# A change to a kernel

A Trainium2 kernel in raw Bass. Each change is traced through the code before it is run; then its result is given, and at the end why.

## The inputs

From the reference program:

~~~python
D_MODEL = 1024
BATCH = 1
SEQ = 256
DEPTH = 1
HEAD_DIM = 64
N_HEADS_MIX = D_MODEL // HEAD_DIM
N_FOX = N_HEADS_MIX // 2
N_MOBA = N_HEADS_MIX - N_FOX
FOX_W = N_FOX * HEAD_DIM
MOBA_W = N_MOBA * HEAD_DIM
IN_COLS = 3 * FOX_W + N_FOX + 3 * MOBA_W
FOX_Q_BLOCK = 128
MOBA_BLOCK = 256
MOBA_TOPK = 3
MOBA_Q_CHUNK = 16
N_BUCKETS = 32
MAX_DISTANCE = 128
N_MEM = 256
N_CROSS_HEADS = 4
CROSS_HEAD_DIM = D_MODEL // N_CROSS_HEADS
N_EXPERTS = 32
TOP_K = 4
D_EXPERT = D_MODEL
SWIGLU_LIMIT = 7.0
SWIGLU_ALPHA = 1.702
EXPERT_BLOCK = 128
DEEPNORM_ALPHA = (2 * DEPTH) ** 0.25
DEEPNORM_BETA = (8 * DEPTH) ** -0.25
LN_EPS = 1e-5
kernel_name = "fox_moba_hymba_deepnorm_moe"
_drawn_inputs = setup_inputs
def setup_inputs(seed: int = 0) -> dict:
    key = jax.random.key(seed)
    ks = jax.random.split(key, 24)
    D, L, F, E = D_MODEL, DEPTH, D_EXPERT, N_EXPERTS
    beta = DEEPNORM_BETA
    def nrm(k, shape, scale):
        return jax.random.normal(k, shape, jnp.float32) * scale
    col_scale = jnp.concatenate([
        jnp.ones((2 * FOX_W,), jnp.float32), jnp.full((FOX_W,), beta, jnp.float32),
        jnp.ones((N_FOX + 2 * MOBA_W,), jnp.float32), jnp.full((MOBA_W,), beta, jnp.float32)])
    return {
        "x": nrm(ks[0], (BATCH, SEQ, D), 1.0),
        "mem": nrm(ks[1], (BATCH, N_MEM, D), 1.0),
        "w_in": nrm(ks[2], (L, D, IN_COLS), D ** -0.5) * col_scale,
        "b_forget": 3.0 + nrm(ks[3], (L, N_FOX), 1.0),
        "w_mix_out": nrm(ks[4], (L, D, D), beta * D ** -0.5),
        "rel_bias": nrm(ks[5], (N_BUCKETS, N_MOBA), 0.5),
        "ln1_g": 1.0 + nrm(ks[6], (L, D), 0.02),
        "ln1_b": nrm(ks[7], (L, D), 0.02),
        "w_cq": nrm(ks[8], (L, D, D), D ** -0.5),
        "w_ck": nrm(ks[9], (L, D, D), D ** -0.5),
        "w_cv": nrm(ks[10], (L, D, D), beta * D ** -0.5),
        "w_co": nrm(ks[11], (L, D, D), beta * D ** -0.5),
        "ln2_g": 1.0 + nrm(ks[12], (L, D), 0.02),
        "ln2_b": nrm(ks[13], (L, D), 0.02),
        "w_router": nrm(ks[14], (L, D, E), D ** -0.5),
        "b_router": nrm(ks[15], (L, E), 0.01),
        "w_gate_up": nrm(ks[16], (L, E, D, 2 * F), beta * D ** -0.5),
        "b_gate_up": nrm(ks[17], (L, E, 2 * F), 0.01),
        "w_down": nrm(ks[18], (L, E, F, D), beta * F ** -0.5),
        "b_down": nrm(ks[19], (L, E, D), 0.01),
        "ln3_g": 1.0 + nrm(ks[20], (L, D), 0.02),
        "ln3_b": nrm(ks[21], (L, D), 0.02),
    }
def setup_inputs(seed=0):
    import zlib
    import numpy as np
    out = dict(_drawn_inputs(seed))
    spreads = {}
    factors = {'rel_bias': 2.713,
     'b_router': 20.811,
     'b_gate_up': 26.391,
     'b_down': 8.0,
     'ln3_g': 8.725,
     'ln3_b': 8.12}
    for name, (base, spread) in spreads.items():
        noise = np.random.default_rng([zlib.crc32(name.encode()), seed]).standard_normal(out[name].shape)
        drawn = base * np.exp(spread * noise) if base else spread * noise
        out[name] = __import__('jax').numpy.asarray(drawn.astype(out[name].dtype))
    for name, factor in factors.items():
        out[name] = (out[name] * factor).astype(out[name].dtype)
    return out
~~~

## The kernel

This version passes the check below. Parts that the changes do not touch are left out, as marked.

~~~python
import math
from contextlib import ExitStack
import numpy as np
import concourse.bass as bass
from concourse import mybir
P = 128
D = 1024
T = 256
TT = T // P
KD = D // P
HD = 64
NFOX = 8
# ... lines 13 to 27 left out
HALF = 512
CAP = 64
NBUCKETS, MAXDIST = 32, 128
XB = T // CAP - 1
NQ = NE * XB
MAXX = (T * TOPK) // CAP
NSTEP = NE + MAXX + 2
C_ID = 0
C_AID = C_ID + P
C_TRI = C_AID + P
C_ONE = C_TRI + P
# ... lines 39 to 46 left out
C_EPS = C_BLK + 1
C_STK = C_EPS + 1
C_HM = C_STK + NE
NCONST = C_HM + P
BASE_PAIR = 6
# ... lines 52 to 54 left out
CH = 6
GUC = 4
GUJ = KD // GUC
DNJ = KD // (CH - GUC)
SLOT = GUJ * 2 * F
# ... lines 60 to 66 stand in the diff
         (0, 4): 5, (0, 5): 0, (1, 4): 1, (1, 5): 2}
PIECES = [(4, 0, 2), (4, 2, 4), (5, 0, 2), (5, 2, 3), (5, 3, 4)]
# ... lines 69 to 110 left out
def prefix_jobs():
    order = [("xT", j) for j in range(4)]
# ... lines 113 to 141 left out
def hybrid_layer(nc, x, mem, w_in, b_forget, w_mix_out, rel_bias, ln1_g, ln1_b, w_cq, w_ck, w_cv, w_co,
# ... lines 143 to 150 left out
    with ctx:
        ctx.enter_context(nc.allow_non_contiguous_dma("rows of weights, skewed and broadcast rows"))
        def sb(name, shape, dt=f32):
            return ctx.enter_context(nc.sbuf_tensor(name, shape, dt))
        def sem(name):
            return ctx.enter_context(nc.semaphore(name))
        ring = sb("ring", [P, CH, SLOT])
        K = sb("K", [P, NCONST])
        x_nat = sb("x_nat", [P, TT, D])
        reg_a = sb("reg_a", [P, 2048])
# ... lines 161 to 163 left out
        reg_k = sb("reg_k", [P, 2048])
        reg_v = sb("reg_v", [P, TT, D])
        reg_kv = sb("reg_kv", [P, 4096])
        kcT = reg_kv[:, 0:2048].rearrange("p (k m) -> p k m", k=KD)
        vc = reg_kv[:, 2048:4096].rearrange("p (t d) -> p t d", t=2)
# ... lines 169 to 175 stand in the diff
        c8 = sb("c8", [P, 3 * P])
        ccol = sb("ccol", [P, TT, NFOX])
# ... lines 178 to 181 left out
        mv = sb("mv", [P, 3, TT, 2])
        rstd = sb("rstd", [P, 3, TT, 2])
# ... lines 184 to 187 left out
        nmr = sb("nmr", [P, TT])
# ... lines 189 to 203 left out
        GT = sb("GT", [P, TT, NSTEP])
        SEL = sb("SEL", [P, NSTEP])
# ... lines 206 to 218 stand in the diff
        bsel = after[:, 1280:1536].rearrange("p (i c) -> p i c", i=2)
# ... lines 220 to 222 left out
        decay0 = reg_kv[:, 2048:3072].rearrange("p (h s) -> p h s", h=NFOX)
# ... lines 224 to 231 stand in the diff
        qcT = reg_q[:, 0:2048].rearrange("p (i t) -> p i t", i=KD)
        xgT = PT[:, :, :].rearrange("p a b -> p (a b)").rearrange("p (k c) -> p k c", k=KD)
# ... lines 234 to 236 left out
        bdn = after[:, 0:1024]
# ... lines 238 to 249 stand in the diff
        acc = [[bank[4], bank[5]], [bank[6], bank[7]]]
# ... lines 251 to 260 left out
        rel_in = sem("rel_in")
# ... lines 262 to 267 stand in the diff
        t5_stored = sem("t5_stored")
# ... lines 269 to 282 left out
        var_ready = sem("var_ready")
        std_ready = sem("std_ready")
        xhat_ready = sem("xhat_ready")
# ... lines 286 to 294 stand in the diff
        mask_ready = sem("mask_ready")
# ... lines 296 to 298 left out
        tab_done, tab_sb, pos_done, over_done = sem("tab_done"), sem("tab_sb"), sem("pos_done"), sem("over_done")
# ... lines 300 to 307 stand in the diff
        sg_ready = sem("sg_ready")
        bsel_ready = sem("bsel_ready")
        xgTa_done, xgTb_done = sem("xgTa_done"), sem("xgTb_done")
        xgTa_sb, xgTb_sb = sem("xgTa_sb"), sem("xgTb_sb")
        gu_done, gu_read = sem("gu_done"), sem("gu_read")
        g_ready, sig_ready, gs_ready, h_ready = sem("g_ready"), sem("sig_ready"), sem("gs_ready"), sem("h_ready")
        hT_done, hT_sb = sem("hT_done"), sem("hT_sb")
        y_done, y_sb = sem("y_done"), sem("y_sb")
# ... lines 316 to 325 left out
        def wait_filled(eng, name):
            b, n = JOB[name]
            eng.wait_ge(filled[b], n + 1)
        def wait_evacuated(eng, name):
            b, n = JOB[name]
            eng.wait_ge(evacuated[b], n + 1)
# ... lines 332 to 354 left out
        def chunk_source(e, c):
            if c < GUC:
                w = w_gate_up[0][bass.ds(e, 1), c * GUJ * P:(c + 1) * GUJ * P, :]
                return w.rearrange("o (p j) n -> p (o j) n", p=P)
            w = w_down[0][bass.ds(e, 1), (c - GUC) * DNJ * P:(c - GUC + 1) * DNJ * P, :]
            return w.rearrange("o (p j) n -> p (o j) n", p=P)
# ... lines 361 to 367 stand in the diff
        block = ctx.enter_context(nc.Block())
        @block.sync
        def _(sp):
            def load_small(g):
                if g == "qf":
                    sp.dma_start(K[:, 0:P], consts[:, 0:P]).then_inc(ident_in, 16)
                    sp.dma_start(x_nat[:, 0, :], x[0, 0:P, :]).then_inc(x_in[0], 16)
                    w = group_source(g)
                    for k0, k1, arrived in ((0, 2, first_in[0]), (2, 4, first_in[1]), (4, KD, group_in[0])):
                        sp.dma_start(group_tile(g)[:, k0:k1, :], w[:, k0:k1, :]).then_inc(arrived, 16)
# ... lines 378 to 380 left out
                elif g == "kf":
                    sp.dma_start(K[:, P:NCONST], consts[:, P:NCONST]).then_inc(const_in, 16)
                    sp.wait_ge(rel_one, 1)
                    sp.dma_start(rel1[0:NBUCKETS, :], rel_bias).then_inc(rel_in, 16)
                elif g == "vf":
                    sp.dma_start(mem_nat, mem[0].rearrange("(t p) d -> p t d", p=P)).then_inc(mem_in, 16)
                elif g == "vm":
                    for i, v in enumerate((ln1_g, ln1_b, ln2_g, ln2_b)):
# ... lines 389 to 394 stand in the diff
                    continue
# ... lines 396 to 398 left out
            def load_chunk(e, c, n):
                sp.dma_start(slot_tile(n, c), chunk_source(e, c)).then_inc(slot_in[n % NSLOT], 16)
            def load_half(n, j, arrived):
                e, c = OPENING[n]
                half = (GUJ if c < GUC else DNJ) // 2
                rows = slice(j * half, (j + 1) * half)
                sp.dma_start(slot_tile(n, c)[:, rows, :], chunk_source(e, c)[:, rows, :]).then_inc(arrived, 16)
            def wait_opening(n):
                e, c = OPENING[n]
                if e > 1:
                    wait_used(c, e + 1)
                elif c == GUC - 1:
                    sp.wait_ge(gu_done, e + 1)
                elif c == CH - 1:
                    sp.wait_ge(y_done, e + 1)
                else:
                    sp.wait_ge(chunks_used, e * (GUC - 1) + c + 1 if c < GUC else 2 * (GUC - 1) + e + 1)
            def wait_used(c, n):
                if c == GUC - 1:
                    sp.wait_ge(gu_done, n)
                elif c == CH - 1:
                    sp.wait_ge(y_done, n)
# ... lines 421 to 426 stand in the diff
                else:
# ... lines 428 to 463 stand in the diff
                    wait_used(c, e)
                    load_chunk(e, c, c)
            for c in range(GUC):
# ... lines 467 to 476 left out
            for piece, (c, j0, j1) in zip(piece_in, PIECES):
# ... lines 478 to 483 stand in the diff
                sp.wait_ge(y_done, NE)
                with sp.Fori(0, pairs * 2) as m:
                    e = sp.value_load(ctl[0:1, bass.ds(m, 1)], min_val=0, max_val=NE - 1)
                    for c in range(CH):
                        wait_used(c, m + NE)
                        load_chunk(e, c, c)
            for tt in range(TT):
                cols = slice(tt * HALF, (tt + 1) * HALF)
                sp.wait_ge(biased, tt + 1)
                sp.dma_start(out[0, tt * P:(tt + 1) * P, cols], y3[:, tt, cols]).then_inc(stored, 16)
            sp.wait_ge(stored, 16 * TT * 2)
        @block.gpsimd
        def _(pool):
# ... lines 497 to 500 left out
            def normalise(h, wid):
                pool.wait_ge(rsum_ready, h + 1)
                for tt, (a, b) in enumerate(wid):
                    last = nc.gpsimd.tensor_scalar(L[:, h % 4, a:b], L[:, h % 4, a:b],
                                                   rsums[:, h, tt:tt + 1], None, ALU.mult)
                last.then_inc(probs_ready, 1)
            def gain_and_bias(i, dst, tag):
                pool.wait_ge(ln_in[i], 32)
                for tt in range(TT):
# ... lines 510 to 512 left out
                    nc.gpsimd.tensor_tensor(dst[:, tt, :], dst[:, tt, :], lnb[i], ALU.add).then_inc(ln_out, 1)
# ... lines 514 to 517 left out
            nc.gpsimd.tensor_tensor(decay1[:, :, P:T], decay1[:, :, P:T], diagonal, ALU.add).then_inc(decay_ready, 1)
            for h in range(NH):
                normalise(h, [(0, P), (P, 3 * P)])
            gain_and_bias(0, x1, "x1T")
            pool.wait_ge(lncol_in, 64)
            pool.wait_ge(router_in, 32)
            for i in range(2):
                last = nc.gpsimd.tensor_tensor(gbw[:, i, :, :], wr[:, :, :],
# ... lines 526 to 540 stand in the diff
            nc.gpsimd.tensor_tensor(y3[:, 0, cols], y3[:, 0, cols], lng[2][:, cols], ALU.mult).then_inc(gained3_pool, 1)
            pool.wait_ge(gained3_pool, 1)
            nc.gpsimd.tensor_tensor(y3[:, 0, cols], y3[:, 0, cols], lnb[2][:, cols], ALU.add).then_inc(biased_pool, 1)
            cols = slice(0, HALF)
            pool.wait_ge(gained3, 2)
            nc.gpsimd.tensor_tensor(y3[:, 1, cols], y3[:, 1, cols], lnb[2][:, cols], ALU.add).then_inc(biased_pool, 1)
        @block.scalar
        def _(act):
            steps = [0]
            def chain(ins):
# ... lines 551 to 559 stand in the diff
            def two(name):
                return B(name)[:, :].rearrange("p (a t) -> p a t", a=2)
            act.dma_start(x_nat[:, 1, :], x[0, P:2 * P, :]).then_inc(x_in[1], 16)
            for j in (0, 2):
                copy(("xT", j), reg_b[:, 2 * j:2 * j + 2, :], B(("xT", j))[:, :].rearrange("p (a t) -> p a t", a=2))
# ... lines 565 to 600 left out
            for what, *n in MIXER:
# ... lines 602 to 608 left out
                if 0 <= s - 1 < NPAIR:
                    for h in (2 * (s - 1), 2 * (s - 1) + 1):
                        copy(("pt", h), probsT[h % 4], B(("pt", h))[:, 0:3 * P])
                if 0 <= s - 2 < NPAIR:
                    i = s - 2
                    copy(("o", i), oT[:, i, :], B(("o", i))[:, 0:T])
                if s < NPAIR:
# ... lines 616 to 622 stand in the diff
                                     bias=K[:, C_EPS:C_EPS + 1]).then_inc(std_ready, 1)
# ... lines 624 to 636 left out
            nc.scalar.activation(x1[:, 1, HALF:D], x1[:, 1, HALF:D], ACT.Identity, scale=rstd[:, 0, 1, 1:2],
                                 bias=nmr[:, 1:2]).then_inc(xhat_act, 1)
            xT_copy("x1T", 0, 1)
            evac_projection("cv1", 0)
            for what, *n in CROSS:
# ... lines 642 to 647 left out
                if 0 <= s - 1 < NCH:
# ... lines 649 to 651 left out
                    copy(("cpt", h), PT[:, h % 2, :])
                if 0 <= s - 2 < NCH:
# ... lines 654 to 678 stand in the diff
            last.then_inc(gexp_ready, 1)
            nc.scalar.activation(warm[:, 3:4], K[:, C_EPS:C_EPS + 1], ACT.Sigmoid)
            act.wait_ge(moe_zeroed, 1)
# ... lines 682 to 692 stand in the diff
                    nc.scalar.activation(sig, gbuf, ACT.Sigmoid, scale=SW_ALPHA).then_inc(sig_ready, 1)
                    if i == 0:
                        act.wait_ge(sgT_done, p + 1)
                        nc.scalar.activation(SgT[:, :, :], xy_ps[:, :].rearrange("p (i t) -> p i t", i=2),
                                             ACT.Copy).then_inc(sgT_sb, 1)
# ... lines 698 to 701 left out
                    nc.scalar.activation(hT_last if last and i == 1 else hT, tr_ps[:, :], ACT.Copy).then_inc(hT_sb, 1)
# ... lines 703 to 726 left out
            def normalise3(tt, half):
                std(2, tt)
                act.wait_ge(nmr3_ready, tt + 1)
                nc.scalar.activation(y3[:, 0, HALF:D] if tt == 0 else acc[tt][half][:, :], acc[tt][half][:, :], ACT.Identity,
                                     scale=rstd[:, 2, tt, 1:2], bias=nmr[:, tt:tt + 1]).then_inc(xhat3_ready, 1)
            normalise3(0, 1)
            normalise3(1, 0)
            for tt in range(TT):
                cols = slice((1 - tt) * HALF, (2 - tt) * HALF)
# ... lines 736 to 738 left out
        def _(dve):
# ... lines 740 to 744 left out
            def copy(name, dst, src=None):
                wait_filled(dve, name)
                evac(nc.vector.tensor_copy(dst, B(name)[:, :] if src is None else src), name)
# ... lines 748 to 950 left out
            def select(i, step):
                nc.vector.tensor_scalar(bsel[:, i, :], K[:, C_HM:C_HM + P], SEL[:, bass.ds(step, 1)], None,
                                        ALU.mult).then_inc(bsel_ready, 1)
            ranks(0)
            places(S, 0, False, (0,)).then_inc(s_tile0_ready, 1)
            for i in range(2):
# ... lines 957 to 984 stand in the diff
                                                      op0=ALU.mult, op1=ALU.mult, accum_out=gsum[:, tt, 0:1])
            chain(last)
            chain(nc.vector.reciprocal(gsum[:, :, 1], gsum[:, :, 0]))
# ... lines 988 to 993 stand in the diff
                dve.wait_ge(tab_sb, 1)
                chain(nc.vector.tensor_reduce(out=cand[:, 0:1], in_=repT[:, 0, :], op=ALU.max, axis=AX))
                chain(nc.vector.tensor_scalar(repT[:, 0, :], repT[:, 0, :], K[0:NQ, C_BLK:C_BLK + 1], None, ALU.subtract))
                nc.vector.tensor_scalar(cand[:, 1:2], cand[:, 0:1], K[0:NQ, C_BLK:C_BLK + 1], None, ALU.is_gt).then_inc(cand_ready, 1)
# ... lines 998 to 1000 left out
                nc.vector.tensor_scalar(Pq[:, :], K[0:NQ, C_IO32:C_IO32 + MAXX], cand[:, 2:3], cand[:, 1:2],
                                        ALU.is_equal, ALU.mult).then_inc(pq_ready, 1)
# ... lines 1003 to 1009 left out
                nc.vector.tensor_scalar(ctl[:, MAXX:MAXX + 1], ov[0:1, 6 * MAXX:6 * MAXX + 1], 0.5, 0.25,
                                        ALU.mult, ALU.add).then_inc(tables_ready, 1)
                dve.wait_ge(tables_ready, 1)
            for b in range(XB):
# ... lines 1014 to 1020 stand in the diff
                dve.wait_ge(gu_done, n1)
                nc.vector.tensor_scalar(gbuf, banks[0][:, :], LIMIT, None, ALU.min).then_inc(g_ready, 1)
# ... lines 1023 to 1026 left out
                nc.vector.tensor_tensor(gbuf, gbuf, sig, ALU.mult).then_inc(gs_ready, 1)
                dve.wait_ge(gs_ready, n1)
                dve.wait_ge(gu_read, n1)
                nc.vector.scalar_tensor_tensor(out=ubuf, in0=ubuf, scalar=1.0, in1=gbuf,
                                               op0=ALU.add, op1=ALU.mult).then_inc(h_ready, 1)
# ... lines 1032 to 1034 left out
            for i in range(2):
                dve.wait_ge(y_done, i + 1)
                nc.vector.tensor_copy(ysb[:, i, :], xy_ps[:, :]).then_inc(y_sb, 1)
                if i == 0:
                    places(Sg, 1, True).then_inc(sg_ready, 1)
            def pair(p, with_base=False):
                for i in range(2):
# ... lines 1042 to 1047 stand in the diff
                    else:
                        places(Sg, p + 1, True).then_inc(sg_ready, 1)
                    dve.wait_ge(y_done, n1)
                    nc.vector.tensor_copy(ysb[:, i, :], xy_ps[:, :]).then_inc(y_sb, 1)
            with dve.Fori(1, BASE_PAIR) as p:
# ... lines 1053 to 1078 left out
            def gain3(tt, half):
                cols = slice(half * HALF, (half + 1) * HALF)
                nc.vector.scalar_tensor_tensor(out=acc[tt][half][:, :], in0=acc[tt][half][:, :], scalar=mv[:, 2, tt, 0:1],
                                               in1=lng[2][:, cols], op0=ALU.subtract, op1=ALU.mult).then_inc(gained3, 1)
            def scale_and_bias3(tt, half, n):
                cols = slice(half * HALF, (half + 1) * HALF)
# ... lines 1085 to 1102 left out
            cols = slice(0, HALF)
# ... lines 1104 to 1107 left out
        def _(pe):
            mm = nc.tensor.matmul
# ... lines 1110 to 1223 left out
            for what, *item in MIXER:
# ... lines 1225 to 1270 left out
                if s < NPAIR:
# ... lines 1272 to 1281 left out
                    for h, r in zip(heads, rows):
                        fill(mm(B(("qk", h))[:, P:3 * P], qT[r, i, P:T], kT[r, i, :], start=True, stop=True,
                                skip_group_check=True), ("qk", h))
            def normed_arrived(tag):
                def arrived(k):
# ... lines 1287 to 1365 left out
            def rank(tt):
# ... lines 1367 to 1370 left out
                fill(mm(B(name)[:, 0:NE], tri, M[:, tt, :], start=(tt == 0), stop=True), name)
            def gather(half, tiles=range(TT)):
                for tt in tiles:
# ... lines 1374 to 1380 stand in the diff
            tokens_out("co0", 0, ocT, cross_arrived)
# ... lines 1382 to 1390 left out
            transpose_residual(1, 1)
# ... lines 1392 to 1413 stand in the diff
                pe.wait_ge(tab_sb, 1)
                for tt in range(TT):
                    for half in range(2):
                        mm(acc[tt][half][:, :], repT[:, 1, tt * P:(tt + 1) * P], bdn[0:NQ, half * HALF:(half + 1) * HALF],
# ... lines 1418 to 1427 left out
            def scatter(i, opens=False, tiles=range(TT)):
                for tt in tiles:
                    for half in range(2):
                        rows = slice(half * CAP, (half + 1) * CAP)
# ... lines 1432 to 1437 left out
            def biases(n, i, banks=(gate_ps, up_ps), opens=True):
# ... lines 1439 to 1441 left out
                for g, ps in enumerate(banks):
                    rows = slice(g * 2 * NE, (g + 1) * 2 * NE)
                    mm(ps[:, :], bsel[rows, i, :], bgu[rows, :], start=opens, stop=False, skip_group_check=True)
            def chunk(p, i, c, stage):
# ... lines 1446 to 1464 stand in the diff
                    n, loads = c, p * 2 + (i + 1 + RINGED + (1 if c < 1 else 0) - 1)
                pe.wait_ge(slot_in[n % NSLOT], loads * 16)
                return slot_tile(n, c)
            def gate_up(p, i, stage, banks=(gate_ps, up_ps), behind={}, opens=False):
                if i == 0:
                    pe.wait_ge(xgTa_sb, p + 1)
                for k in range(KD):
                    if i == 0 and k == KD // 2:
                        pe.wait_ge(xgTb_sb, p + 1)
# ... lines 1474 to 1476 left out
                    for ps, c0 in zip(banks, (0, F)):
                        for half in range(2):
                            col = c0 + half * HALF
                            last = mm(ps[half * CAP:(half + 1) * CAP, :], xgT[:, k, i * CAP:(i + 1) * CAP],
                                      w[:, j, col:col + HALF], start=(opens and k == 0), stop=(k == KD - 1),
                                      skip_group_check=True)
                    if j == GUJ - 1 and k < KD - 1:
                        last.then_inc(chunks_used, 1)
                        if c in behind:
# ... lines 1486 to 1512 stand in the diff
                for j in range(4):
                    last = nc.tensor.transpose(tr_ps[:, j * P:(j + 1) * P], ubuf[:, j:j + DNJ * (P - 1) + 1:DNJ], ident)
# ... lines 1515 to 1599 left out
            def pair(p, stage, with_base=False):
# ... lines 1601 to 1628 left out
                pe.wait_ge(xgTa_sb, p + 2)
                pe.wait_ge(hT_sb, p * 2 + 2)
                down(p, 1, stage)
                if stage == "further":
                    pe.wait_ge(y_sb, p * 2 + 2)
# ... lines 1634 to 1636 left out
            wait_evacuated(pe, ("rT", 0, 1))
            wait_evacuated(pe, ("rpart", 0))
            rank_of_first_tile()
            pe.wait_ge(bgu_in, 64)
# ... lines 1641 to 1650 stand in the diff
            for p in range(1, OPEN):
                pair(p, "open")
            with pe.Fori(OPEN, BASE_PAIR) as p:
# ... lines 1654 to 1680 left out
~~~

## The check

Each version is built for the chip and then run in the instruction-level simulator with its race detector on. The run must end, and the outputs must be finite and agree with the reference within bounds. A version can fail by a data race, a semaphore race, a deadlock, NaN or inf, wrong values, a read of memory that it has not written, or a refusal by the build. The simulator fills memory that was never written with NaN and refuses most reads of bytes that still belong to an earlier tile.

## Change 1, to the kernel above

~~~diff
--- before.py
+++ after.py
@@ -60,7 +60,8 @@
 ORDER = [4, 0, 1, 5, 6, 7, 8, 2, 3]
 NSLOT = len(ORDER)
 OPEN = 2 * NSLOT // CH
-OPENING = ([(i, c) for i in range(2) for c in range(GUC)] + [(i, c) for i in range(2) for c in range(GUC, CH)]
+OPENING = ([(i, c) for i in range(2) for c in range(GUC) if (i, c) != (0, 0)]
+           + [(i, c) for i in range(2) for c in range(GUC, CH)]
            + [(e, c) for e in range(2, OPEN * 2) for c in range(CH)])
 RINGED = OPEN * 2 * CH // NSLOT - OPEN * 2
 FINAL = {(0, 0): 0, (0, 1): 1, (0, 2): 2, (0, 3): 3, (1, 0): 6, (1, 1): 7, (1, 2): 8, (1, 3): 4,
@@ -169,7 +170,7 @@
         L = sb("L", [P, 4, 512])
         PT = sb("PT", [P, 2, 512])
         NCt = sb("NCt", [P, 2, 3 * P])
-        lncol = sb("lncol", [P, 4, KD])
+        lncol = sb("lncol", [P, 6, KD])
         wf = sb("wf", [P, KD, NE])
         bf = sb("bf", [NFOX, 1])
         rel1 = sb("rel1", [NBUCKETS + 1, NMOBA])
@@ -206,13 +207,13 @@
         cand = sb("cand", [NQ, 4])
         Pq = sb("Pq", [NQ, MAXX])
         ctl = sb("ctl", [1, MAXX + 1], i32)
-        lng = [reg_a[:, 0:1024], x_nat[:, 0, :], x_nat[:, 0, :]]
-        lnb = [reg_a[:, 1024:2048], x_nat[:, 1, :], x_nat[:, 1, :]]
+        lng = [reg_a[:, 0:1024], None, x_nat[:, 0, :]]
+        lnb = [reg_a[:, 1024:2048], None, x_nat[:, 1, :]]
         t5row = L[0:NMOBA, 0, 0:3 * P]
         after = L[:, :, :].rearrange("p a b -> p (a b)")
-        flat_v = reg_v[:, :, :].rearrange("p t d -> p (t d)")
+        flat_a = reg_a[:, :]
         rep = K[:, C_MASK:C_MASK + 384].rearrange("p (j t q) -> p j t q", j=2, t=TT)
-        repT = flat_v[0:NQ, 1536:2048].rearrange("p (j t) -> p j t", j=2)
+        repT = flat_a[0:NQ, 1536:2048].rearrange("p (j t) -> p j t", j=2)
         S = after[:, 1024:1280].rearrange("p (t c) -> p t c", t=TT)
         Sg = reg_k[:, 512:1024].rearrange("p (t c) -> p t c", t=TT)
         SgT = reg_k[:, 0:512].rearrange("p (i t) -> p i t", i=2)
@@ -224,8 +225,8 @@
         t5t = reg_a[:, :].rearrange("p (h s) -> p h s", h=NMOBA)
         t5rev = t5t[:, :, ::-1]
         mem_nat = reg_a[:, :].rearrange("p (t d) -> p t d", t=2)
-        x2 = mem_nat
-        y3 = mem_nat
+        y3 = reg_v
+        diag = x_nat[:, :, :].rearrange("p s (k f) -> p s k f", k=KD)
         qT = reg_q[:, 0:2048].rearrange("p (i t) -> p i t", i=NPAIR)
         probsT = [PT[:, 0, 0:3 * P], PT[:, 1, 0:3 * P], NCt[:, 0, :], NCt[:, 1, :]]
         kT = reg_k[:, :].rearrange("p (i t) -> p i t", i=NH // 2)
@@ -238,12 +239,14 @@
         memT = reg_c
         ocT = reg_k[:, :].rearrange("p (k t) -> p k t", k=KD)
         oT = reg_q[:, 2048:4096].rearrange("p (k t) -> p k t", k=KD)
-        ysb = flat_v[:, 512:1536].rearrange("p (i n) -> p i n", i=2)
+        ysb = flat_a[:, 512:1536].rearrange("p (i n) -> p i n", i=2)
         rT = after[:, 0:1024].rearrange("p (k t) -> p k t", k=KD)
         gbuf = reg_k[:, 1024:1536]
         ubuf = reg_k[:, 1536:2048]
-        sig = reg_v[:, 0, 0:512]
+        sig = flat_a[:, 0:512]
         x1 = reg_v
+        x2hat = reg_v
+        scaled_x2 = (gbuf, sig)
         ident = K[:, C_ID:C_ID + P]
         bank = [ctx.enter_context(nc.psum_tensor(f"bank{b}", [P, HALF], f32)) for b in range(8)]
         gate_ps, up_ps, xy_ps, tr_ps = bank[0], bank[1], bank[2], bank[3]
@@ -262,6 +265,7 @@
         rel_one = sem("rel_one")
         lncol_in = sem("lncol_in")
         ln_in = [sem(f"ln{i}_in") for i in range(3)]
+        lncol2_in = sem("lncol2_in")
         router_in = sem("router_in")
         bgu_in = sem("bgu_in")
         bdn_in = sem("bdn_in")
@@ -286,9 +290,9 @@
         gained = sem("gained")
         ln_out = sem("ln_out")
         gw_ready, gsum_ready = sem("gw_ready"), sem("gsum_ready")
-        nmr_ready, xn_ready, gained2 = sem("nmr_ready"), sem("xn_ready"), sem("gained2")
-        gained2_dve = sem("gained2_dve")
-        x2_pool, x2_dve = sem("x2_pool"), sem("x2_dve")
+        nmr_ready, x2hat_ready = sem("nmr_ready"), sem("x2hat_ready")
+        diag_ready, gain_done, scaled_ready, scaled_used = (sem("diag_ready"), sem("gain_done"), sem("scaled_ready"),
+                                                            sem("scaled_used"))
         s_tile0_ready = sem("s_tile0_ready")
         ntop_ready = sem("ntop_ready")
         gexp_ready = sem("gexp_ready")
@@ -300,8 +304,9 @@
         tables_ready = sem("tables_ready")
         moe_zeroed = sem("moe_zeroed")
         slot_in = [sem(f"slot_in{n}") for n in range(NSLOT)]
-        lent_in, ahead_in, ahead2_in = sem("lent_in"), sem("ahead_in"), sem("ahead2_in")
-        ahead3_in, ahead4_in, opened = sem("ahead3_in"), sem("ahead4_in"), sem("opened")
+        lent_in = [sem(f"lent_in{k}") for k in range(3)]
+        ahead_in = [sem(f"ahead_in{k}") for k in range(3)]
+        opened = sem("opened")
         piece_in = [sem(f"piece_in{j}") for j in range(len(PIECES))]
         chunks_used = sem("chunks_used")
         s_ready = sem("s_ready")
@@ -361,7 +366,8 @@
         def rows_of(flat, c):
             return flat.rearrange("p (j n) -> p j n", j=GUJ if c < GUC else DNJ)
         far = [reg_q[:, :], reg_bc[:, :, :, :].rearrange("p a k t -> p (a k t)"), reg_kv[:, :]]
-        lent = reg_k[:, :].rearrange("p (j n) -> p j n", j=1)
+        lent = [x_nat[:, :, :].rearrange("p (j a) d -> p j (a d)", j=1), reg_a[:, :].rearrange("p (j n) -> p j n", j=1),
+                reg_k[:, :].rearrange("p (j n) -> p j n", j=1)]
         def slot_tile(n, c):
             s = ORDER[n % NSLOT]
             return rows_of(ring[:, s, :] if s < GSLOTS else far[s - GSLOTS], c)
@@ -389,6 +395,10 @@
                         sp.dma_start(lncol[:, i, :], v[0].rearrange("(k p) -> p k", p=P)).then_inc(lncol_in, 16)
                     sp.dma_start(wr[:, :, :], w_router[0].rearrange("(k p) n -> p k n", p=P)).then_inc(router_in, 16)
                     sp.dma_start(brow[:, :], b_router.to_broadcast([P, NE])).then_inc(router_in, 16)
+                elif g == "wo0":
+                    for i, v in enumerate((ln2_g, ln2_b)):
+                        sp.dma_start(lncol[:, 4 + i, :].rearrange("p (c j) -> p c j", j=GUJ),
+                                     v[0].rearrange("(c p j) -> p c j", p=P, j=GUJ)).then_inc(lncol2_in, 16)
             for n, g in enumerate(GROUPS):
                 load_small(g)
                 if n == 0:
@@ -421,6 +431,9 @@
                 else:
                     counted = c + 1 if c < GUC else c
                     sp.wait_ge(chunks_used, n * (CH - 2) + (counted - (CH - 2)))
+            def load_lent(k, of, arrived):
+                e, c = of
+                sp.dma_start(lent[k], chunk_source(e, c)[:, k % GUJ:k % GUJ + 1, :]).then_inc(arrived, 16)
             for n, slot in enumerate(ORDER):
                 if slot < GSLOTS:
                     wait_filled(sp, ([g for g in GROUPS if GROUPS.index(g) % GSLOTS == slot][-1], 1))
@@ -428,36 +441,30 @@
                     wait_filled(sp, ("co" if slot == GSLOTS + 2 else "cqk", NCH - 1))
                 if n == 0:
                     load_half(0, 1, slot_in[0])
-                    load_half(NSLOT, 0, ahead_in)
+                    load_half(NSLOT, 0, ahead_in[0])
+                    wait_evacuated(sp, ("wo1", 1))
+                    load_lent(0, (0, 0), lent_in[0])
+                    sp.wait_ge(ln_out, TT)
+                    load_lent(1, (0, 0), lent_in[1])
                     continue
                 if n == NSLOT - 1:
-                    sp.dma_start(lent, chunk_source(0, 0)[:, 0:1, :]).then_inc(lent_in, 16)
+                    load_lent(2, (0, 1), lent_in[2])
                 load_chunk(*OPENING[n], n)
-            sp.wait_ge(gained2, 2)
-            sp.wait_ge(gained2_dve, 2)
-            sp.dma_start(lng[2], ln3_g.to_broadcast([P, D])).then_inc(ln_in[2], 16)
-            sp.wait_ge(x2_pool, 2)
-            sp.wait_ge(x2_dve, 2)
-            sp.dma_start(lnb[2], ln3_b.to_broadcast([P, D])).then_inc(ln_in[2], 16)
             sp.wait_ge(opened, 1)
-            load_half(NSLOT, 1, slot_in[0])
+            load_half(NSLOT + 1, 0, ahead_in[1])
             sp.wait_ge(opened, 2)
-            load_half(NSLOT + 1, 0, ahead2_in)
+            load_half(NSLOT + 1, 1, slot_in[1])
             sp.wait_ge(opened, 3)
-            load_half(NSLOT + 1, 1, slot_in[1])
+            load_half(NSLOT + 2, 0, ahead_in[2])
             sp.wait_ge(opened, 4)
-            load_half(NSLOT + 2, 0, ahead3_in)
-            wait_opening(2)
             load_half(NSLOT + 2, 1, slot_in[2])
             sp.wait_ge(opened, 5)
-            load_half(NSLOT + 3, 0, ahead4_in)
-            wait_opening(3)
-            load_half(NSLOT + 3, 1, slot_in[3])
-            for n in range(NSLOT + 4, OPEN * 2 * CH):
+            load_half(NSLOT, 1, slot_in[0])
+            for n in range(NSLOT + 3, len(OPENING)):
                 wait_opening(n - NSLOT)
                 load_chunk(*OPENING[n], n)
             for c in range(CH):
-                wait_opening(OPEN * 2 * CH - NSLOT + c)
+                wait_opening(3 * NSLOT + c)
                 load_chunk(OPEN * 2, c, c)
             with sp.Fori(OPEN * 2 + 1, NE - 2) as e:
                 for c in range(CH):
@@ -478,6 +485,8 @@
                 if j0 == 0:
                     wait_used(c - 3, NE - 1)
                 sp.dma_start(slot_tile(FINAL[1, c], c)[:, j0:j1, :], chunk_source(NE - 1, c)[:, j0:j1, :]).then_inc(piece, 16)
+            sp.dma_start(lng[2], ln3_g.to_broadcast([P, D])).then_inc(ln_in[2], 16)
+            sp.dma_start(lnb[2], ln3_b.to_broadcast([P, D])).then_inc(ln_in[2], 16)
             sp.wait_ge(tables_ready, 1)
             pairs = sp.value_load(ctl[0:1, MAXX:MAXX + 1], min_val=0, max_val=MAXX // 2)
             with sp.If(pairs > 0):
@@ -526,15 +535,14 @@
                                                lncol[:, 2 + i, :].rearrange("p (k e) -> p k e", e=1).to_broadcast([P, KD, NE]),
                                                ALU.mult)
             last.then_inc(gw_ready, 1)
-            pool.wait_ge(ln_in[1], 32)
-            for n, (tt, half) in enumerate(((0, 0), (0, 1))):
-                cols = slice(half * HALF, (half + 1) * HALF)
-                pool.wait_ge(xn_ready, n + 1)
-                nc.gpsimd.tensor_tensor(x2[:, tt, cols], x2[:, tt, cols], lng[1][:, cols], ALU.mult).then_inc(gained2, 1)
-                pool.wait_ge(gained2, n + 1)
-                nc.gpsimd.tensor_tensor(x2[:, tt, cols], x2[:, tt, cols], lnb[1][:, cols], ALU.add).then_inc(x2_pool, 1)
             wait_filled(pool, ("rpart", 1))
             nc.gpsimd.memset(bdn, 0.0).then_inc(moe_zeroed, 1)
+            pool.wait_ge(gu_done, 1)
+            for i in range(2):
+                last = nc.gpsimd.tensor_tensor(
+                    diag[:, i, :, :], K[:, C_AID:C_AID + P].rearrange("p (k f) -> p k f", k=1).to_broadcast([P, KD, P]),
+                    lncol[:, 2 + i, :].rearrange("p (k f) -> p k f", f=1).to_broadcast([P, KD, P]), ALU.mult)
+            last.then_inc(diag_ready, 1)
             pool.wait_ge(ln_in[2], 32)
             pool.wait_ge(xhat3_ready, 1)
             cols = slice(HALF, D)
@@ -551,9 +559,6 @@
                 steps[0] += 1
                 ins.then_inc(act_step, 1)
                 act.wait_ge(act_step, steps[0])
-            def load_ln(i, g, b):
-                act.dma_start(lng[i], g.to_broadcast([P, D])).then_inc(ln_in[i], 16)
-                act.dma_start(lnb[i], b.to_broadcast([P, D])).then_inc(ln_in[i], 16)
             def copy(name, dst, src=None, scale=1.0):
                 wait_filled(act, name)
                 evac(nc.scalar.activation(dst, B(name)[:, :] if src is None else src, ACT.Copy, scale=scale), name)
@@ -616,7 +621,8 @@
                     for h in (2 * s, 2 * s + 1):
                         exps(h, [(0, P), (P, 3 * P)]).then_inc(exp_done, 1)
             wait_evacuated(act, ("qk", NH - 1))
-            load_ln(0, ln1_g, ln1_b)
+            act.dma_start(lng[0], ln1_g.to_broadcast([P, D])).then_inc(ln_in[0], 16)
+            act.dma_start(lnb[0], ln1_b.to_broadcast([P, D])).then_inc(ln_in[0], 16)
             def std(i, tt):
                 act.wait_ge(var_ready, TT * i + tt + 1)
                 nc.scalar.activation(rstd[:, i, tt, 0:1], mv[:, i, tt, 1:2], ACT.Sqrt,
@@ -654,25 +660,27 @@
                     h = s - 2
                     copy(("co", h), ocT[:, 2 * h:2 * h + 2, :], B(("co", h))[:, :].rearrange("p (a t) -> p a t", a=2))
             act.wait_ge(ln_out, TT)
-            load_ln(1, ln2_g, ln2_b)
             nc.scalar.activation(warm[:, 1:2], K[:, C_EPS:C_EPS + 1], ACT.Sqrt)
             for r in range(4):
                 act.dma_start(bgu[r * NE:(r + 1) * NE, :], b_gate_up[0][:, r * HALF:(r + 1) * HALF]).then_inc(bgu_in, 16)
             def normalise(tt, half):
                 cols = slice(half * HALF, (half + 1) * HALF)
                 act.wait_ge(nmr_ready, tt + 1)
-                nc.scalar.activation(x2[:, tt, cols], x1[:, tt, cols], ACT.Identity, scale=rstd[:, 1, tt, 1:2],
-                                     bias=nmr[:, tt:tt + 1]).then_inc(xn_ready, 1)
+                wait_filled(act, ("rT", tt, half))
+                nc.scalar.activation(x2hat[:, tt, cols], x1[:, tt, cols], ACT.Identity, scale=rstd[:, 1, tt, 1:2],
+                                     bias=nmr[:, tt:tt + 1]).then_inc(x2hat_ready, 1)
             def four(name):
                 return B(name)[:, :].rearrange("p (k t) -> p k t", k=4)
             std(1, 0)
+            copy(("rT", 0, 0), rT[:, 0:4, :], four(("rT", 0, 0)))
             for half in range(2):
                 normalise(0, half)
-            copy(("rT", 0, 0), rT[:, 0:4, :], four(("rT", 0, 0)))
             copy(("rT", 1, 0), rT[:, 0:4, :], four(("rT", 1, 0)))
             copy(("rT", 1, 1), rT[:, 4:8, :], four(("rT", 1, 1)))
             std(1, 1)
             nc.scalar.activation(warm[:, 2:3], K[:, C_EPS:C_EPS + 1], ACT.Exp)
+            for half in range(2):
+                normalise(1, half)
             act.wait_ge(ntop_ready, 1)
             for tt in range(TT):
                 last = nc.scalar.activation(E[:, tt, :], lg[:, tt, :], ACT.Exp, bias=ntop[:, tt:tt + 1])
@@ -682,11 +690,14 @@
             act.dma_start(bdn[0:NE, :], b_down[0]).then_inc(bdn_in, 16)
             def evac_xgT(half, m):
                 act.wait_ge((xgTa_done, xgTb_done)[half], m)
-                nc.scalar.activation(xgT[:, 4 * half:4 * half + 4, :],
-                                     (xy_ps, tr_ps)[half][:, :].rearrange("p (k c) -> p k c", k=4),
-                                     ACT.Copy).then_inc((xgTa_sb, xgTb_sb)[half], 1)
+                for j in range(4):
+                    k = 4 * half + j
+                    last = nc.scalar.activation(xgT[:, k, :], (xy_ps, tr_ps)[half][:, j * P:(j + 1) * P], ACT.Identity,
+                                                scale=lncol[:, 4, k:k + 1], bias=lncol[:, 5, k:k + 1])
+                last.then_inc((xgTa_sb, xgTb_sb)[half], 1)
+            act.wait_ge(lncol2_in, 32)
+            evac_xgT(1, 1)
             evac_xgT(0, 1)
-            evac_xgT(1, 1)
             def pair(p, last=False):
                 for i in range(2):
                     act.wait_ge(g_ready, p * 2 + (i + 1))
@@ -957,28 +968,13 @@
                 select(i, i)
             chain(residual_half(1, x1, x1, ("co1", 1), 1, 1))
             variance(1, 1)
-            def gain2(half):
-                cols = slice(half * HALF, (half + 1) * HALF)
-                nc.vector.scalar_tensor_tensor(out=x2[:, 1, cols], in0=x1[:, 1, cols], scalar=mv[:, 1, 1, 0:1],
-                                               in1=lng[1][:, cols], op0=ALU.subtract, op1=ALU.mult).then_inc(gained2_dve, 1)
-            def scale_and_bias2(half):
-                cols = slice(half * HALF, (half + 1) * HALF)
-                dve.wait_ge(gained2_dve, half + 1)
-                nc.vector.scalar_tensor_tensor(out=x2[:, 1, cols], in0=x2[:, 1, cols], scalar=rstd[:, 1, 1, 1:2],
-                                               in1=lnb[1][:, cols], op0=ALU.mult, op1=ALU.add).then_inc(x2_dve, 1)
-            dve.wait_ge(ln_in[1], 32)
-            dve.wait_ge(var_ready, TT + 2)
-            gain2(0)
             rpart_copy(1)
             scaled(1)
             logits(1)
             nc.vector.tensor_scalar(ntop[:, :], top[:, :, 0], -1.0, None, ALU.mult).then_inc(ntop_ready, 1)
             mask(1)
-            scale_and_bias2(0)
             ranks(1)
             places(S, 0, False, (1,)).then_inc(s_ready, 1)
-            gain2(1)
-            scale_and_bias2(1)
             dve.wait_ge(gexp_ready, 1)
             for tt in range(TT):
                 last = nc.vector.scalar_tensor_tensor(out=E[:, tt, :], in0=E[:, tt, :], scalar=1.0, in1=M[:, tt, :],
@@ -988,6 +984,16 @@
             for tt in range(TT):
                 last = nc.vector.tensor_scalar(GT[:, tt, 0:NE], E[:, tt, :], gsum[:, tt, 1:2], None, ALU.mult)
             chain(last)
+            def scaled_residual():
+                dve.wait_ge(h_ready, 2 * BASE_PAIR + 1)
+                for half in range(2):
+                    cols = slice(half * HALF, (half + 1) * HALF)
+                    dve.wait_ge(gain_done, half + 1)
+                    if half > 0:
+                        dve.wait_ge(scaled_used, half)
+                    for tt in range(TT):
+                        last = nc.vector.tensor_tensor(scaled_x2[tt], xy_ps[:, :], x2hat[:, tt, cols], ALU.mult)
+                    last.then_inc(scaled_ready, 1)
             def further_blocks():
                 dve.wait_ge(tab_done, 1)
                 nc.vector.tensor_copy(repT[:, :, :], xy_ps[0:NQ, :].rearrange("p (j t) -> p j t", j=2)).then_inc(tab_sb, 1)
@@ -1014,7 +1020,7 @@
                 nc.vector.tensor_copy(rep[:, 0, :, b * NE:(b + 1) * NE], RK[:, :, 0:NE])
                 last = nc.vector.tensor_copy(rep[:, 1, :, b * NE:(b + 1) * NE], GT[:, :, 0:NE])
             last.then_inc(rep_ready, 1)
-            dve.wait_ge(chunks_used, 1)
+            dve.wait_ge(chunks_used, GUC - 1)
             places(Sg, 0, True).then_inc(sg_ready, 1)
             def swiglu(p, i, banks=(gate_ps, up_ps)):
                 n1 = p * 2 + (i + 1)
@@ -1042,6 +1048,7 @@
                     n1 = p * 2 + (i + 1)
                     swiglu(p, i)
                     if with_base and i == 0:
+                        scaled_residual()
                         further_blocks()
                     if i == 0:
                         places(S, p + 1, False).then_inc(s_ready, 1)
@@ -1374,7 +1381,7 @@
                     for j in range(4):
                         k = 4 * half + j
                         d = (k // GUJ) * GUJ * P + k % GUJ
-                        last = mm((xy_ps, tr_ps)[half][:, j * P:(j + 1) * P], x2[:, tt, d:d + GUJ * (P - 1) + 1:GUJ],
+                        last = mm((xy_ps, tr_ps)[half][:, j * P:(j + 1) * P], x2hat[:, tt, d:d + GUJ * (P - 1) + 1:GUJ],
                                   S[:, tt, :], start=(tt == 0 and j == 0), stop=(tt == TT - 1), skip_group_check=True)
                 if TT - 1 in tiles:
                     last.then_inc((xgTa_done, xgTb_done)[half], 1)
@@ -1392,22 +1399,32 @@
             wait_evacuated(pe, ("router", 0))
             wait_evacuated(pe, ("rank", 0))
             pe.wait_ge(s_tile0_ready, 1)
-            pe.wait_ge(x2_pool, 2)
-            gather(0, (0,))
+            pe.wait_ge(x2hat_ready, 2)
+            gather(1, (0,))
             router_part(1, 1)
             router(1)
-            gather(1, (0,))
+            gather(0, (0,))
             def base(p):
+                pe.wait_ge(diag_ready, 1)
+                pe.wait_ge(y_sb, p * 2)
+                for half in range(2):
+                    rows = slice(4 * half, 4 * half + 4)
+                    if half > 0:
+                        pe.wait_ge(scaled_ready, half)
+                    mm(xy_ps[:, :], one, diag[:, 0, rows, :].rearrange("p k f -> p (k f)"),
+                       start=True, stop=True).then_inc(gain_done, 1)
+                    for tt in range(TT):
+                        mm(acc[tt][half][:, :], one, diag[:, 1, rows, :].rearrange("p k f -> p (k f)"),
+                           start=False, stop=False, skip_group_check=True)
+                    pe.wait_ge(scaled_ready, half + 1)
+                    for tt in range(TT):
+                        last = mm(acc[tt][half][:, :], ident, scaled_x2[tt], start=False, stop=False, skip_group_check=True)
+                    last.then_inc(scaled_used, 1)
                 pe.wait_ge(rep_ready, 1)
-                pe.wait_ge(y_sb, p * 2)
                 for j in range(2):
                     for tt in range(TT):
                         last = nc.tensor.transpose(xy_ps[0:NQ, j * T + tt * P:j * T + (tt + 1) * P], rep[:, j, tt, :], ident)
                 last.then_inc(tab_done, 1)
-                for tt in range(TT):
-                    for half in range(2):
-                        mm(acc[tt][half][:, :], K[:, C_AID:C_AID + P], x2[:, tt, half * HALF:(half + 1) * HALF],
-                           start=False, stop=False, skip_group_check=True)
                 pe.wait_ge(cand_ready, 1)
                 mm(xy_ps[0:NQ, 0:1], K[0:NQ, C_STR:C_STR + NQ], cand[:, 1:2], start=True, stop=True).then_inc(pos_done, 1)
                 pe.wait_ge(bdn_in, 16)
@@ -1446,19 +1463,13 @@
                 if stage == "open":
                     n = OPENING.index((p * 2 + i, c))
                     loads = n // NSLOT + 1
-                    if n == NSLOT:
-                        pe.wait_ge(ahead_in, 16)
-                    elif n == NSLOT + 1:
-                        pe.wait_ge(ahead2_in, 16)
-                    elif n == NSLOT + 2:
-                        pe.wait_ge(ahead3_in, 16)
-                    elif n == NSLOT + 3:
-                        pe.wait_ge(ahead4_in, 16)
+                    if NSLOT <= n < NSLOT + 3:
+                        pe.wait_ge(ahead_in[n - NSLOT], 16)
                 elif stage == "loop":
                     n, loads = c, p * 2 + (i + 1 + RINGED)
                 elif stage == "final":
                     n = FINAL[i, c]
-                    loads = OPEN * 2 * CH // NSLOT + 1
+                    loads = len(range(n, len(OPENING), NSLOT)) + 1
                     if n < CH:
                         loads += NE - 2 - OPEN * 2 + ((i, c) == (0, 5))
                 else:
@@ -1486,27 +1497,26 @@
                             behind[c]()
                 last.then_inc(gu_done, 1)
             def first_gate_up():
-                pe.wait_ge(xgTa_sb, 1)
-                for k in (1, 2, 3, 0, 4, 5, 6, 7):
-                    if k == 4:
-                        pe.wait_ge(xgTb_sb, 1)
+                pe.wait_ge(xgTb_sb, 1)
+                order = (4, 5, 6, 7, 3, 2, 0, 1)
+                for k in order:
+                    if k == 3:
+                        pe.wait_ge(xgTa_sb, 1)
                     c, j = k // GUJ, k % GUJ
-                    if k == 0:
-                        pe.wait_ge(lent_in, 16)
-                        w = lent
+                    if k < 3:
+                        pe.wait_ge(lent_in[k], 16)
+                        w = lent[k][:, 0, :]
                     else:
-                        w = chunk(0, 0, c, "open")
+                        w = chunk(0, 0, c, "open")[:, j, :]
                     for ps, c0 in zip((gate_ps, up_ps), (0, F)):
                         for half in range(2):
                             col = c0 + half * HALF
                             last = mm(ps[half * CAP:(half + 1) * CAP, :], xgT[:, k, 0:CAP],
-                                      w[:, j, col:col + HALF], start=False, stop=(k == KD - 1), skip_group_check=True)
-                    if k in (1, 2, 3, 4, 6):
+                                      w[:, col:col + HALF], start=False, stop=(k == order[-1]), skip_group_check=True)
+                    if k >= 3:
                         last.then_inc(opened, 1)
-                    elif k == 0:
-                        last.then_inc(chunks_used, 2)
-                    elif k == 5:
-                        last.then_inc(chunks_used, 1)
+                    elif k == 2:
+                        last.then_inc(chunks_used, GUC - 1)
                 last.then_inc(gu_done, 1)
             def transpose_h(n1):
                 pe.wait_ge(h_ready, n1)
@@ -1641,10 +1651,9 @@
             biases(0, 0)
             rank(1)
             pe.wait_ge(s_ready, 1)
-            pe.wait_ge(x2_dve, 1)
+            pe.wait_ge(x2hat_ready, 4)
+            gather(1, (1,))
             gather(0, (1,))
-            pe.wait_ge(x2_dve, 2)
-            gather(1, (1,))
             for b in range(8):
                 pe.wait_ge(evacuated[b], USES[b])
             first_pair()
~~~

### Trace

1. Hunks, in order.
 - `OPENING` drops (0,0). `lncol` grows to six rows. `lng[1]`/`lnb[1]` become None.
 - `repT`, `ysb` and `sig` move from `reg_v` to `reg_a`. `y3` and `x2hat` become `reg_v`. `diag` views `x_nat`. `scaled_x2` = (`gbuf`, `sig`).
 - Semaphores are renamed or added. `lent` becomes three buffers: `x_nat`, `reg_a`, `reg_k`.
 - SP: a `lncol2_in` load, new lent and half loads, later ln3 loads.
 - Pool: LN2 work is removed and `diag` added. ACT: in-place normalise of both tiles, affine `evac_xgT`.
 - DVE: `gain2` is removed, `scaled_residual` added, and the `chunks_used` wait becomes 3.
 - PE: gather order, `base`, `chunk` and `first_gate_up` change.

2. Ring numbering. OPENING is now 0:(0,1), 1:(0,2), 2:(0,3), 3..6:(1,0..3), 7:(0,4), 8:(0,5), 9:(1,4), 10:(1,5), 11:(2,0), ..., 34:(5,5): 35 entries. Slots 0..7 get four loads and slot 8 gets three.
 - Loop stage at p=3, i=0: loads = 6+1-2 = 5, which is four plus expert 6.
 - Experts 6..29 give slots 0..5 24 more loads, 28 in all. `final` asks 4+1+24 = 29 there, 5 for slots 6 and 7, and `len(range(8,35,9))+1` = 4 for slot 8. All agree.
 - Expert 6 in slot c waits for OPENING[27+c], the last user of slot c (27..32).

3. Half loads. `first_gate_up` runs k = 4,5,6,7,3,2,0,1.
 - k=4 reads slot 1 row 0 and makes `opened` 1. SP then loads half 0 of n=10 on `ahead_in[1]`, not on `slot_in[1]`, so k=5's wait for 16 cannot be met by it.
 - k=5 frees row 1 (`opened` 2). k=6 and k=7 free slot 2's rows (3, 4). k=3 frees slot 0 row 1 (5), followed by `load_half(NSLOT, 1, slot_in[0])`.
 - Slot 0 row 0 was never used by n=0, because k=2 reads `lent[2]`, so `ahead_in[0]` may be loaded early. A down chunk's half is 2 rows of 1024, the same 2048 elements as one gate row.
 - n=9,10,11 wait for both their ahead semaphore and `slot_in` ≥ 32. The next load, n=12, waits for (1,0): `chunks_used` ≥ 4. The first gate gives 3 at k=2 and expert 1 then adds one, so the count is met.

4. Lent buffers. k=0 and k=1 take rows 0 and 1 of (0,0), and k=2 takes row 0 of (0,1). This matches `k % GUJ`.
 - Is `x_nat` still read? SP first waits for the evacuation of ("wo1", 1). The residual's helper is left out; the name is that of the last mixer output job, and nothing printed reads `x_nat` later.
 - `reg_a` held ln1's gain and bias. Pool's last read of each tile carries `ln_out`, and SP waits for TT.
 - `reg_k` is loaded where it was before. `Sg` lies in `reg_k`, and DVE now waits `chunks_used` ≥ 3, raised only after k=2.
 - `sig` and `ysb` in `reg_a` are written after `gu_done`, thus after k=1 was read.

5. In-place normalise. Could ACT overwrite `x1` before PE has transposed it? `wait_filled(act, ("rT", tt, half))` precedes each half. Statistics are read by DVE before the nmr it signals. The copy of ("rT",0,0) now comes first and holds nothing back. Tile 1 needs `nmr_ready` ≥ 2, whereas the old ACT code asked only for 1. The increments are in left-out DVE lines, so whether tile 1 raises it cannot be seen. ACT places this wait after `std(1, 1)`, so no cycle shows on the printed lines.

6. Affine after the gather. Column d of gather index k is (k//2)·256 + k%2 + 2p. The new load uses `"(c p j) -> p c j"` with j=2, so `lncol[:, 4, k]` is the same feature. Two DMAs give 32, and ACT waits for 32. An empty slot now holds the bias instead of 0. Its expert result is finite and meets zero columns in `Sg`. A used column has a single one, so g·x̂+b is exact in form. Four activations with one increment on the last are safe, since the Trainium skill's TensorE page gives ScalarE a strict FIFO queue. Scale and bias are `[P,1]` operands, which is legal.

7. Swapped gathers. gather(1) into bank 3 now precedes `router_part(1, 1)`. Is bank 3 free? The waits for ("router",0) and ("rank",0) stand before either gather. The old order put router(1) between the two gathers with no printed wait after it, so it should use neither bank. The job table is left out, so rT(1,1)'s bank remains unseen. `x2hat_ready` ≥ 2 then ≥ 4 matches two halves per tile. ACT evacuates half 1 first, as PE wants it first.

8. `diag`. Pool waits for `gu_done` 1, after which lent[0] has been read. Its entries are alpha·I[p,f]·v[128k+p]. A ones matmul yields alpha·v[128k+f] on every row, provided `one` is all ones, and rows 4·half..+4 are the 512 columns of that half. Rows 2 and 3 of `lncol` are ln2_g and ln2_b. So acc receives alpha·b and alpha·g·x̂, the former alpha·x2. The constants and lncol reached pool through earlier waits, `lncol_in` and PE's `gu_done` among them.

9. `base` handshake at p=6.
 - PE waits `y_sb` ≥ 12 and writes `xy_ps` (`gain_done` 1). DVE, past `h_ready` 13, writes gbuf and sig (`scaled_ready` 1). PE adds them (`scaled_used` 1).
 - PE then waits `scaled_ready` 1 and overwrites `xy_ps` (`gain_done` 2). DVE waits 2 and used 1. PE waits `scaled_ready` 2, then transposes the tables.
 - No cycle arises, because `base` already had to follow gate_up(6,0): `cand_ready` came after swiglu(6,0).
 - Could gbuf or sig be overwritten early? DVE's next write follows `tab_done`, later in PE order than both reads. ACT's next sigmoid follows `g_ready`.
 - The multiply has one PSUM input, and acc uses banks 4..7 only.

10. The ends. `bdn` keeps its wait for ("rpart",1). ln3 loads overwrite diag only after `wait_used(..., NE - 1)`, which lies beyond base on the PE queue. `y3` overwrites `x2hat` after the last gathers, as it overwrote x2 before. The removed x2 waits guarded only removed writes and the early ln3 loads. lncol grows by 64 bytes per partition.

11. Weighing. No printed line leads to a failure. The riskiest new access is the in-place write of x̂ over `x1`, closed by `wait_filled(act, ("rT", tt, half))`. Residual doubt lies in the unseen `nmr_ready` increment and the bank of rT(1,1). The forecast is that the version passes.

Verdict before the run: it passes the check (chance of passing: 77 in 100).

### Result

The version passed the check. It also gave the right result on a Trainium2 chip.

## Why change 1 passed

A near version failed with a data race:

~~~text
RaceCondition: Single-core race (core 0)
WRITE(reg_k) without proper synchronization with prior op READ(reg_k) which is DVE instruction #328, but this WRITE is only synchronized with DVE instructions through #327.
Prior Instruction I-1334 : DVE TensorScalarPtr wait:S[gu_read]>=13 out=[dt.float32@reg_k_set+1536:[[2048, 128], [1, 512]]] in=[dt.float32@reg_k_set+1536:[[2048, 128], [1, 512]], 1, dt.float32@reg_k_set+1024:[[2048, 128], [1, 512]]] op0=AluOpType.add reverse0=False op1=AluOpType.mult reverse1=False apply_transpose=False is_tensor_scalar_addr=False is_scalar_tensor_tensor=True is_tensor_tensor_scan=False negate_second_output=False  update:S[h_ready]++1
[cut]
~~~

From that version to this one:

~~~diff
--- before.py
+++ after.py
@@ -986,4 +986,5 @@
             chain(last)
             def scaled_residual():
+                dve.wait_ge(h_ready, 2 * BASE_PAIR + 1)
                 for half in range(2):
                     cols = slice(half * HALF, (half + 1) * HALF)
~~~

The tightest place is the reuse of `gbuf` inside `base`. At p = 6, i = 0, `swiglu` ends with a `scalar_tensor_tensor` that reads `gbuf` and updates `h_ready`. `scaled_residual()` follows on the same engine and writes `scaled_x2[0]`, which is `gbuf`. Its other waits, `gain_done` and `scaled_used`, count PE work and are not increments of that read.

`dve.wait_ge(h_ready, 2 * BASE_PAIR + 1)` asks for 13, the value `swiglu(6, 0)` brings it to, so the read is complete before the write.

The near version lacks exactly this line. Its message names the prior operation: a DVE read of `reg_k_set+1024`, with `wait:S[gu_read]>=13` and `update:S[h_ready]++1`. The write to `reg_k` was synchronized with DVE only through #327, and the read is #328. The writing instruction is cut off; likely it is the first `tensor_tensor` into `gbuf`.

The deciding rule, that the order of two DVE instructions alone does not cover a read followed by an overwrite, comes from the message. The Trainium skill's VectorE page reports the hazard for a read after a write on one engine and does not measure this direction. Whether the near version goes wrong on a chip: not run.

The other handoffs hold too: `scaled_ready` and `scaled_used` alternate with `gain_done`, and `x2hat` overwrites `x1` after the "rT" fill.

The trace in hindsight. Step 9 decided it by noting "DVE, past `h_ready` 13", but it asked about later overwrites and never named the `gbuf` read this wait protects; step 11 ranked the `x1` overwrite as riskiest instead.
Step 2: "`final` asks 4+1+24 = 29 there" misses the `(i, c) == (0, 5)` term; that chunk, in slot 0, asks 30.
Step 10: "guarded only removed writes and the early ln3 loads" is false. PE's waits on `x2_pool` and `x2_dve` also guarded the gathers' reads; `x2hat_ready` at 2 and 4 replaces them.
Steps 4, 5 and 7 rested on left-out residual, `nmr_ready` and job-table lines. The simulator pass settles those doubts for the checker, and the chip run gave the right result.

To carry over. To carry over: when a change reuses an operand buffer as scratch right after the instruction that last reads it, on the same VectorE queue, check for a wait or an explicit drain that covers that read, such as a wait on that reader's own semaphore at its exact count; handshakes with another engine need not cover it.
